# A change to a kernel

A Trainium2 kernel in raw Bass for eight cores. Each change is traced through the code before it is run; then its result is given, and at the end why.

## The inputs

From the reference program:

~~~python
D_MODEL = 2048
BATCH = 1
SEQ = 16384
DEPTH = 1
MIX_WIDTH = D_MODEL
A_HEAD_DIM = 128
A_WIDTH = MIX_WIDTH // 2
A_HEADS = A_WIDTH // A_HEAD_DIM
A_PATTERNS = ((128, 1), (512, 4), (2048, 16))
B_HEAD_DIM = 64
B_WIDTH = MIX_WIDTH - A_WIDTH
B_HEADS = B_WIDTH // B_HEAD_DIM
B_KV_HEADS = 2
B_GROUP = B_HEADS // B_KV_HEADS
B_KV_WIDTH = B_KV_HEADS * B_HEAD_DIM
B_WINDOW = 128
IN_WIDTH = 3 * A_WIDTH + B_WIDTH + 2 * B_KV_WIDTH
FF_MULTIPLE = 256
D_FF = ((8 * D_MODEL + 3 * FF_MULTIPLE - 1) // (3 * FF_MULTIPLE)) * FF_MULTIPLE
BLOCK = 128
ROPE_THETA = 10000.0
ALPHA = (2 * DEPTH) ** 0.25
BETA = (8 * DEPTH) ** -0.25
LN_EPS = 1e-5
RMS_EPS = 1e-6
kernel_name = "hymba_dilated_sinkswa_deepnorm_swiglu"
def setup_inputs(seed: int = 0) -> dict:
    key = jax.random.key(seed)
    ks = jax.random.split(key, 14)
    f32 = jnp.float32
    x = jax.random.normal(ks[0], (BATCH, SEQ, D_MODEL), f32)
    col_scale = jnp.asarray(np.concatenate([
        np.ones(2 * A_WIDTH, np.float32), np.full(A_WIDTH, BETA, np.float32),
        np.ones(B_WIDTH + B_KV_WIDTH, np.float32), np.full(B_KV_WIDTH, BETA, np.float32)]))
    w_in = jax.random.normal(ks[1], (DEPTH, D_MODEL, IN_WIDTH), f32) * (D_MODEL ** -0.5) * col_scale
    b_in = 0.02 * jax.random.normal(ks[2], (DEPTH, IN_WIDTH), f32)
    sinks = 0.5 * jax.random.normal(ks[3], (DEPTH, B_HEADS), f32)
    g_mix_a = 1.0 + 0.02 * jax.random.normal(ks[4], (DEPTH, A_WIDTH), f32)
    g_mix_b = 1.0 + 0.02 * jax.random.normal(ks[5], (DEPTH, B_WIDTH), f32)
    w_out = jax.random.normal(ks[6], (DEPTH, MIX_WIDTH, D_MODEL), f32) * (MIX_WIDTH ** -0.5) * BETA
    ln1_g = 1.0 + 0.02 * jax.random.normal(ks[7], (DEPTH, D_MODEL), f32)
    ln1_b = 0.02 * jax.random.normal(ks[8], (DEPTH, D_MODEL), f32)
    w_up = jax.random.normal(ks[9], (DEPTH, D_MODEL, 2 * D_FF), f32) * (D_MODEL ** -0.5) * BETA
    w_down = jax.random.normal(ks[10], (DEPTH, D_FF, D_MODEL), f32) * (D_FF ** -0.5) * BETA
    ln2_g = 1.0 + 0.02 * jax.random.normal(ks[11], (DEPTH, D_MODEL), f32)
    ln2_b = 0.02 * jax.random.normal(ks[12], (DEPTH, D_MODEL), f32)
    return {"x": x, "w_in": w_in, "b_in": b_in, "sinks": sinks, "g_mix_a": g_mix_a,
            "g_mix_b": g_mix_b, "w_out": w_out, "ln1_g": ln1_g, "ln1_b": ln1_b,
            "w_up": w_up, "w_down": w_down, "ln2_g": ln2_g, "ln2_b": ln2_b}
~~~

## The kernel

This version passes the check below. Parts that the changes do not touch are left out, as marked.

~~~python
import math
from contextlib import ExitStack
import numpy as np
import concourse.bass as bass
import concourse.mybir as mybir
from concourse.bass_utils import run_bass_kernel_spmd
F32 = mybir.dt.float32
BF16 = mybir.dt.bfloat16
AF = mybir.ActivationFunctionType
ALU = mybir.AluOpType
NCORES = 8
S = 16384
D = 2048
TOK = S // NCORES
KC = D // 128
# ... lines 16 to 21 left out
TS = 512
NT = TOK // TS
ROW = 1024
# ... lines 25 to 29 left out
    def wait_ge(self, sem, value):
        if value > self.passed.get(sem, 0):
            self.passed[sem] = value
            self.eng.wait_ge(sem, value)
# ... lines 34 to 42 left out
TILES = projection_tiles()
NO = {t: n for n, t in enumerate(TILES)}
TURNED = ("k0", "kh", "kb", "q", "k1")
# ... lines 46 to 52 left out
TURN_NO = running(TURNED)
# ... lines 54 to 57 left out
def slot_of(kind, a):
    if kind == "k0":
        return a, 1
    if kind in ("kh", "kb"):
        return 3, 2
    if kind in ("vh", "vb"):
        return 4, 2
    if kind == "q":
# ... lines 66 to 72 stand in the diff
def before_of(n):
    if n in TOGETHER:
        return -1
    return n - 6 if n in (12, 13) else n - 2 if n < 168 else 167
# ... lines 77 to 96 left out
def build(debug=False):
# ... lines 98 to 111 left out
    wout_d = dt("wout", [KC, 128, KC * 128], F32, kind="ExternalInput").ap()
# ... lines 113 to 124 left out
    with stack:
        ARENA_EL = 106400
        arena = stack.enter_context(nc.sbuf_tensor("arena", [128, ARENA_EL], BF16))
        PB = [stack.enter_context(nc.psum_tensor("pb%d" % i, [128, 512], F32)) for i in range(7)]
        PT = stack.enter_context(nc.psum_tensor("pt", [128, 1024], BF16))
        banks = [PB[i][:, :] for i in range(7)] + [PT[:, :].bitcast(F32)]
        def sem(name):
            return stack.enter_context(nc.semaphore(name))
        def sems(name, n):
            return [sem("%s%d" % (name, i)) for i in range(n)]
        def at(o, n, dty):
            nel = n * (2 if dty == F32 else 1)
            assert o + nel <= ARENA_EL, (o, nel)
            v = arena[:, o:o + nel]
            return v.bitcast(F32) if dty == F32 else v
        cur = {"o": 0}
        def take(n, dty):
            ap = at(cur["o"], n, dty)
            cur["o"] = (cur["o"] + n * (2 if dty == F32 else 1) + 15) // 16 * 16
            return ap
        def ring(n, dty, count):
            return [take(n, dty) for i in range(count)]
        cst = take(4 * 128, BF16)
        IDENT, PERMA, PERMB, ONES = (cst[:, i * 128:(i + 1) * 128] for i in range(4))
# ... lines 149 to 153 left out
        h_base = cur["o"]
# ... lines 155 to 158 left out
        o_rb = cur["o"]
        ropeB = ring(1024, F32, 4)
        xo = ring(KC * 512, BF16, 4)
        ropeA = ring(1024, F32, 4)
        o_w = cur["o"]
        wsl = ring(KC * 128, BF16, 5)
        t1 = ring(512, F32, 2)
        t2 = take(512, F32)
        o_bva = cur["o"]
        bva = take(1024, F32)
        kbh = take(128, BF16)
        vbh = take(128, BF16)
# ... lines 171 to 177 stand in the diff
        spill_k = [at(o_rb + 8192 + 2 * KC * 512 + i * 512, 512, BF16) for i in range(16)]
        spill_v = [at(o_w + i * 512, 512, BF16) for i in range(12)]
        spill_o = [at(o_h + 4096 + i * 512, 512, BF16) for i in range(8)]
        halo_x = at(o_h, 4 * KC * 512, BF16).rearrange("p (t k c) -> p t k c", t=4, k=KC)
        cur["o"] = o_h
        kTB = take(TOK, BF16)
        vTB = take(TOK, BF16)
        cur["o"] += 4096
        q4 = []
        for g in range(2):
            q4.append(take(4 * TOK, BF16))
            cur["o"] += 640 if g == 0 else 0
        vnat = take(17 * 128, BF16)
        pb4 = ring(512, BF16, 4)
        lsb4 = ring(512, F32, 2)
        maskB = take(3 * 512, BF16)
        cur["o"] = o_h
# ... lines 195 to 204 stand in the diff
        o_r8 = cur["o"]
        sq = ring(TS, BF16, 2)
        zb = ring(TS, BF16, 2)
        rs = ring(TS, F32, 2)
        acc = [[at(o_r8 + (2 * h + i) * ROW, TS, F32) for i in range(2)] for h in range(2)]
        o_wk = cur["o"]
        wk = ring(TS, F32, 4)
        o_sg = cur["o"]
        sg = ring(TS, F32, 2)
# ... lines 214 to 230 left out
        yt = [[at(o + c * TS, TS, BF16) for c in range(KC)] for o in yt_o]
        wo = [at(h_base + (12 + 2 * n) * ROW, KC * 128, BF16) for n in range(KC)]
        wv = [at(h_base + (20 + 4 * i) * ROW, KC * 256, BF16) for i in range(2)]
        o_z = o_x + 2 * KC * TS
        a11, a12, a21, a22 = (at(o_x + i * 4096, 4096, BF16) for i in range(4))
        s1, s2, s5 = (at(o_z + i * ROW, 4096, BF16) for i in (12, 8, 4))
        s6, s7 = a21, a12
        u1, u6 = (at(o_sg + i * ROW, 1024, BF16) for i in range(2))
        u3, u4, u7 = (at(o_xr + i * ROW, 1024, BF16) for i in range(3))
        c22 = [at(o_r8 + i * ROW, TS, F32) for i in range(2)]
# ... lines 241 to 247 stand in the diff
        maskA_in, maskB_in = sem("maskA_in"), sem("maskB_in")
        k0_out, v0_out, o_out = sems("k0_out", 4), sems("v0_out", 3), sems("o_out", 2)
        ysB_out, yro_out = sems("ysB_out", 2), sems("yro_out", 4)
        kT_in, v_in = sems("kT_in", 2), sems("v_in", 2)
        y_in, wo_in, xr_in = sems("y_in", 2), sems("wo_in", 4), sems("xr_in", 4)
        wk_out, wk_in, zd_out = sems("wk_out", 6), sems("wk_in", 4), sems("zd_out", 4)
        w2_in, wv_in, out_out = sems("w2_in", 3), sems("wv_in", 2), sem("out_out")
        acc_full, acc_act, acc_val = sem("acc_full"), sem("acc_act"), sem("acc_val")
        rot_full, rope_dve = sem("rot_full"), sem("rope_dve")
        vt_full, vt_copied, gmix_set, esink_set = sem("vt_full"), sem("vt_copied"), sem("gmix_set"), sem("esink_set")
        sb_full, sb_exp, sb_mask = sem("sb_full"), sem("sb_exp"), sem("sb_mask")
        ob_full, lb_sum, lb_inv, yb_set = sem("ob_full"), sem("lb_sum"), sem("lb_inv"), sem("yb_set")
# ... lines 260 to 265 stand in the diff
        m_full, copy_set, comb_set, us_set = (sem(n) for n in ("m_full", "copy_set", "comb_set", "us_set"))
        xs_dve, xs_pool, gate_set, h_set = (sem(n) for n in ("xs_dve", "xs_pool", "gate_set", "h_set"))
        dn_full, r_set, zz_set, zsq_set, acc_set = (sem(n) for n in ("dn_full", "r_set", "zz_set", "zsq_set", "acc_set"))
        cast_set, tot_full, ln2_dve, ln2_act, ln2_pool, mc_set = (
            sem(n) for n in ("cast_set", "tot_full", "ln2_dve", "ln2_act", "ln2_pool", "mc_set"))
        pe, act, dve, pool, sp = Prog(nc.tensor), Prog(nc.scalar), Prog(nc.vector), Prog(nc.gpsimd), Prog(nc.sync)
        scale_a, scale_b = 1.0 / math.sqrt(128.0), 1.0 / math.sqrt(64.0)
        def x_cols(half, tt, kc, lo, hi):
            if half == 0:
                return xh[tt][kc // 8][:, (kc % 8) * 512 + lo:(kc % 8) * 512 + hi]
            return xo[tt][:, kc * 512 + lo:kc * 512 + hi]
        def by_block(t, tt):
            return t.rearrange("p (b c i) -> p c b i", b=16, c=4)[:, tt, :, :]
        def by4(t):
            return t.rearrange("p (m a) -> p a m", a=4)
        def like(ap, dst):
            return ap if len(dst.shape) == 2 else ap.rearrange("p (a b) -> p a b", a=dst.shape[1])
        def turned_to(n):
# ... lines 284 to 286 left out
            if kind == "k1":
                return spill_o[(4 * a + b) % 8]
            if kind == "kh":
                return kbh
            if kind == "kb":
                return by_block(kTB, b)
# ... lines 293 to 299 stand in the diff
            kt = kT[h % 2]
            own, halo, blk = kt[:, TOK:2 * TOK], kt[:, 0:TOK], k1[h % 2]
            p2 = lambda j: own[:, 512 * k + 128 * j:512 * k + 128 * j + 128] if j >= 0 else halo[:, 512 * k + 384:512 * k + 512]
# ... lines 303 to 324 stand in the diff
            return yt[0][r // 4] if r % 4 == 0 else yro[(r - r // 4 - 1) % 4]
        def pe_turn(n):
            r = TURN_NO[n] - 1
            w = 128 if TILES[n][0] == "kh" else 512
            perm = PERMA if TILES[n][0] in ("k0", "k1") else PERMB
            pe.wait_ge(cst_in, 16)
            pe.wait_ge(acc_act, ACT_NO[n])
            if r >= 1:
                pe.wait_ge(rope_dve, 3 * r - 1)
            nc.tensor.matmul(banks[2][:, 0:w], perm, pre[r % 2][:, 0:w], start=True, stop=True).then_inc(rot_full, 1)
        def pe_tile(n):
# ... lines 336 to 338 left out
            if n == 169:
                pe.wait_ge(q_dve, 3)
# ... lines 341 to 345 left out
            if kind in VALUES:
# ... lines 347 to 354 left out
                for kc in range(KC):
                    ins = nc.tensor.matmul(pb, x_cols(half, tt, kc, s0, s0 + 128), w[:, kc * 512:(kc + 1) * 512],
                                           start=(kc == 0), stop=(kc == KC - 1))
                ins.then_inc(acc_full, 1)
            else:
                s, load = slot_of(kind, a)
                w = wsl[s]
                pe.wait_ge(w_in[s], 16 * load)
                for kc in range(KC):
# ... lines 364 to 375 left out
                    ins = nc.tensor.matmul(o, w[:, kc * 128:(kc + 1) * 128], x, start=(kc == 0), stop=(kc == KC - 1))
# ... lines 377 to 379 left out
        def pe_tiles_together():
            for half in range(2):
                pe.wait_ge(xh_in[1][half], 16)
                for n in TOGETHER:
                    kind, a, b = TILES[n]
                    s, load = slot_of(kind, a)
                    if half == 0:
                        pe.wait_ge(w_in[s], 16 * load)
                    for kc in range(8 * half, 8 * half + 8):
                        ins = nc.tensor.matmul(banks[bank_of(n)], wsl[s][:, kc * 128:(kc + 1) * 128],
# ... lines 390 to 396 left out
        def pe_turn_v():
            pe.wait_ge(acc_act, ACT_NO[NO["vb", 0, 3]])
            for i in range(3):
                if i:
                    pe.wait_ge(vt_copied, i)
                for j in range(min(8, 17 - 8 * i)):
                    b = 8 * i + j - 1
                    src = vbh if b < 0 else vTB[:, 128 * b:128 * b + 128]
                    ins = nc.tensor.transpose(PT[:, j * 128:(j + 1) * 128], src, IDENT)
                ins.then_inc(vt_full, 1)
        def pe_score_b(si):
            g, qb, prev = step_b(si)
            kb = qb - 1 if prev else qb
            qv = q4[g].rearrange("p (a w) -> p a w", w=512)
            pe.wait_ge(rope_dve, 3 * TURN_NO[NO["q", 4 * g + 3, 3]])
# ... lines 412 to 420 left out
        def pe_value_b(si):
            g, qb, prev = step_b(si)
            kb = qb - 1 if prev else qb
            pe.wait_ge(sb_mask, 2 * si + 2)
            if prev and si >= 2:
                pe.wait_ge(lb_sum, si // 2)
                pe.wait_ge(yb_set, si // 2)
            for e in range(2):
                v0 = (kb + 1) * 128 + 64 * e
                nc.tensor.matmul(PB[5][64 * e:64 * e + 64, :], vnat[:, v0:v0 + 64], pb4[(2 * si + e) % 4],
                                 start=prev, stop=not prev, skip_group_check=True)
            for e in range(2):
                ins = nc.tensor.matmul(PB[6][64 * e:64 * e + 64, :], ONES[:, 0:64], pb4[(2 * si + e) % 4],
                                       start=prev, stop=not prev, skip_group_check=True)
            ins.then_inc(ob_full, 1)
        def pe_query(r, lo, hi):
            h, k = r // 4, r % 4
            if lo == 0:
                s, load = slot_of("qa", h)
                pe.wait_ge(w_in[s], 16 * load)
                if r == 0:
                    pe.wait_ge(acc_act, ACT_NO[166])
                elif r == 1:
                    pe.wait_ge(acc_act, ACT_NO[169])
                else:
                    pe.wait_ge(q_dve, 4 * (r - 1) + 3)
            for kc in range(lo, hi):
                ins = nc.tensor.matmul(banks[0], wsl[h % 2][:, kc * 128:(kc + 1) * 128], x_cols(1, k, kc, 0, 512),
                                       start=(kc == 0), stop=(kc == KC - 1))
            if hi == KC:
                ins.then_inc(q_full, 1)
        def pe_score_a(u):
            r, i = u // 6, u % 6
# ... lines 454 to 503 stand in the diff
                pe.wait_ge(sqd_set, j // 2 + 1)
            elif t == 0:
                pe.wait_ge(sqa_set, j // 2 + 1)
            else:
# ... lines 508 to 510 left out
            elif j == 0 and t == 0:
                pe.wait_ge(q_dve, 4 * 31 + 3)
            elif j == 0 and t == 1:
                pe.wait_ge(sa_exp, 192)
# ... lines 515 to 517 left out
            nc.tensor.matmul(pb, ONES, src, start=(j % 8 == 0), stop=(j % 8 == 7)).then_inc(ss_full, 1)
# ... lines 519 to 522 left out
        def pe_stats(k):
# ... lines 524 to 526 left out
            if n == 0 and t == 0:
                pe.wait_ge(la_inv, 64)
                pe.wait_ge(ya_set, 32)
            elif n == 0 and t == 1:
                pe.wait_ge(sa_exp, 192)
# ... lines 532 to 534 left out
            nc.tensor.matmul(s1, ONES, sq[k % 2], start=(n == 0), stop=(n == KC - 1)).then_inc(st_full, 1)
# ... lines 536 to 541 left out
            w = wv[f] if g < 2 else w2[f % 2]
            return w[:, b * 1024:(b + 1) * 1024]
        def pe_out_part(t, n, lo, hi, begins, ends):
# ... lines 545 to 554 stand in the diff
                ins = nc.tensor.matmul(banks[n % 3], wo[n][:, kc * 128:(kc + 1) * 128], yt[t % 2][kc],
                                       start=(begins and kc == lo), stop=(ends and kc == hi - 1))
            if ends:
                ins.then_inc(o_full, 1)
        def pe_up(g, j):
            ba, bb, bc, bd = banks[0], banks[1], banks[2], banks[7]
# ... lines 561 to 594 left out
            for kc in range(8):
                ins = nc.tensor.matmul(pb, w[:, kc * 128:(kc + 1) * 128], x[:, kc * TS:(kc + 1) * TS],
# ... lines 597 to 606 left out
        def pe_down(p, i, n, h, lo, hi):
# ... lines 608 to 618 left out
            for fc in range(lo, hi):
                ins = nc.tensor.matmul(banks[i % 3], w[:, fc * 128:(fc + 1) * 128], hrow[fc][:, h * TS:(h + 1) * TS],
# ... lines 621 to 623 left out
        def pe_program():
# ... lines 625 to 644 left out
            for u in range(200):
                r, i = u // 6, u % 6
                if u < 192:
                    pe_score_a(u)
                    if u == 0:
                        pe_query(1, 0, 8)
                    if i in (0, 1) and r + 1 < 32:
# ... lines 652 to 670 stand in the diff
                        pe_out_part(t, n, 0, 8, False, True)
                    else:
                        pe_out_part(t, n, 0, KC, True, True)
# ... lines 674 to 699 left out
        def act_evict(n):
# ... lines 701 to 705 left out
            act.wait_ge(acc_full, n + 1)
            if kind in TURNED:
                r = TURN_NO[n] - 1
                dst = pre[r % 2][:, 0:w]
                if r >= 2:
                    act.wait_ge(rot_full, r - 1)
                    act.wait_ge(rope_dve, 3 * (r - 2) + 1)
            else:
                dst = vbh if kind == "vh" else by_block(vTB, b)
            nc.scalar.activation(out=dst, in_=like(src, dst), func=AF.Identity, bias=binb[:, ch:ch + 1],
                                 scale=1.0).then_inc(acc_act, 1)
        def act_exp_b(si):
            for e in range(2):
# ... lines 719 to 722 left out
                nc.scalar.activation(out=pb4[s % 4], in_=sB[s % 3], func=AF.Exp, scale=scale_b).then_inc(sb_exp, 1)
        def act_inverse_b(b):
            l_ = lsb4[b % 2]
            act.wait_ge(lb_sum, b + 1)
            nc.scalar.activation(out=l_, in_=l_, func=AF.Ln).then_inc(lb_inv, 1)
# ... lines 728 to 746 stand in the diff
            c = CH_ORDER[j]
            if t == 0:
                dst = first_sq[j % 8]
                if j < 8:
                    act.wait_ge(y_in[0], 16)
                    act.wait_ge(q_full, 28)
                    act.wait_ge(q_dve, 4 * 31 if j >= 4 else 4 * 28)
                else:
                    act.wait_ge(ya_set, 4 * c + 1)
                    act.wait_ge(ss_full, j - 7)
            else:
                dst = rq[j % 2]
                act.wait_ge(y_in[t % 2], 16 if t == 1 else 16 * (t // 2 + 1))
                act.wait_ge(ss_full, 16 * t + j - 1)
            nc.scalar.activation(out=dst, in_=yt[t % 2][c], func=AF.Square).then_inc(sqa_set, 1)
        def act_root(t, g):
# ... lines 763 to 766 left out
            else:
                act.wait_ge(q_dve, 128)
            nc.scalar.activation(out=rs[g], in_=banks[0] if t == 0 else banks[7], func=AF.Ln, bias=1024.0 * RMS_EPS,
                                 scale=1.0).then_inc(rt_set, 1)
            act.wait_ge(rt_set, e + 1)
            nc.scalar.activation(out=rs[g], in_=rs[g], func=AF.Exp, scale=-0.5).then_inc(rt_set, 1)
# ... lines 773 to 794 left out
        def act_ln1(t, n):
            k, (s, use) = 16 * t + n, ln1_slot(t, n)
            act.wait_ge(ln1_dve, 2 * k + 2)
            if t < 2:
                nc.scalar.activation(out=xt[t][n], in_=wk2[s], func=AF.Identity, bias=lnp[:, 1, n:n + 1],
                                     scale=lnp[:, 0, n:n + 1]).then_inc(x_set, 1)
            nc.scalar.dma_start(out=x1s_d[n, :, t * TS:(t + 1) * TS], in_=wk2[s]).then_inc(wk_out[s], 16)
        def act_up_copy(g, i):
            src, dst = ((banks[0], c22[g % 2]), (banks[1], m2s), (banks[2], c11))[i]
# ... lines 804 to 826 left out
        def act_residual(j):
# ... lines 828 to 830 left out
            nc.scalar.activation(out=xr[k % 4], in_=xr[k % 4], func=AF.Identity, bias=lnp[:, 1, n:n + 1],
                                 scale=lnp[:, 0, n:n + 1]).then_inc(r_set, 1)
        def act_reload(j):
# ... lines 834 to 836 left out
            nc.scalar.activation(out=xt[t % 2][n], in_=wk[j % 4], func=AF.Identity, bias=lnp[:, 1, n:n + 1],
                                 scale=lnp[:, 0, n:n + 1]).then_inc(x_set, 1)
# ... lines 839 to 868 left out
        def act_ln2(m):
# ... lines 870 to 872 left out
            nc.scalar.activation(out=z, in_=z, func=AF.Identity, bias=lnp[:, 3, n:n + 1],
                                 scale=lnp[:, 2, n:n + 1]).then_inc(ln2_act, 1)
            act.wait_ge(ln2_act, m + 1)
            nc.scalar.dma_start(out=outT_d[n, :, t * TS:(t + 1) * TS], in_=z).then_inc(wk_out[m % 4], 16)
        def act_tail_copies(h):
            act.wait_ge(fin_act, 3 * (6 + h) + 3)
            act.wait_ge(dn_full, 62)
            for i in range(2):
                nc.scalar.copy(out=mc[h][i], in_=stat_banks(h)[i]).then_inc(mc_set, 1)
        def act_tail(h, n):
# ... lines 883 to 887 left out
            nc.scalar.activation(out=z, in_=z, func=AF.Identity, bias=lnp[:, 3, n:n + 1],
                                 scale=lnp[:, 2, n:n + 1]).then_inc(ln2_act, 1)
        def act_program():
# ... lines 891 to 893 left out
            nc.scalar.activation(out=esink, in_=esink, func=AF.Exp).then_inc(esink_set, 1)
            act_evict(NO["kh", 0, 0])
            act_evict(NO["vh", 0, 0])
            for k in range(104):
# ... lines 898 to 900 left out
                    act_exp_b(si)
                    if si and si % 2 == 0:
                        act_inverse_b(si // 2 - 1)
# ... lines 904 to 914 stand in the diff
                        act_square(0, j)
                if u == ROOT_B:
                    act_root(0, 1)
# ... lines 918 to 1015 left out
        def dve_value(n):
            kind, g, m = TILES[n]
            c = 16 * g + m
            if kind == "v0":
                dst = spill_v[c % 12]
                dve.wait_ge(v0_out[c // 4 % 3], 64 * (c // 12))
            else:
                dst = spill_o[c % 8]
# ... lines 1024 to 1028 left out
        def dve_mask_b(si):
            g, qb, prev = step_b(si)
            mi = (2 if qb == 0 else 1) if prev else 0
# ... lines 1032 to 1037 left out
        def dve_sums_b(b):
            g, l_ = b // 16, lsb4[b % 2]
# ... lines 1040 to 1044 left out
        def dve_finish_b(b):
            g, qb, l_ = b // 16, b % 16, lsb4[b % 2]
# ... lines 1047 to 1050 left out
        def dve_query(r, part):
# ... lines 1052 to 1055 left out
            if part == 0:
# ... lines 1057 to 1063 left out
                nc.vector.scalar_tensor_tensor(out=b_[0:64, :], in0=qb_[64:128, :], scalar=bias[64:128], in1=sn[64:128, :],
                                               op0=ALU.add, op1=ALU.mult).then_inc(q_dve, 1)
            elif part == 1:
                nc.vector.scalar_tensor_tensor(out=b_[64:128, :], in0=qb_[0:64, :], scalar=bias[0:64], in1=sn[0:64, :],
                                               op0=ALU.add, op1=ALU.mult).then_inc(q_dve, 1)
            else:
                if r < 3:
                    dve.wait_ge(ob_full, 64)
                else:
                    dve.wait_ge(sa_full, 6 * (r - 2))
                dve.wait_ge(q_dve, 4 * r + 3)
                nc.vector.tensor_tensor(out=qr[r % 3], in0=a_, in1=b_, op=ALU.subtract).then_inc(q_dve, 1)
        def dve_turn_k(h, c):
# ... lines 1077 to 1079 left out
            else:
                dve.wait_ge(sa_full, 24 * (h - 1))
            src = kT[h % 2]
            if c == 0:
                nc.vector.tensor_copy(out=k1[h % 2][:, 0:128].rearrange("p (c i) -> p c i", c=4),
                                      in_=src[:, 0:TOK].rearrange("p (c w) -> p c w", c=4)[:, :, 480:512]).then_inc(k1_set, 1)
            nc.vector.tensor_copy(out=k1[h % 2][:, 128:].rearrange("p (b c i) -> p c b i", b=16, c=4)[:, c, :, :],
                                  in_=src[:, TOK + 512 * c:TOK + 512 * c + 512].rearrange("p (b i) -> p b i",
                                                                                          b=16)).then_inc(k1_set, 1)
        def dve_mask_a(u):
            i, k = u % 6, u // 6 % 4
# ... lines 1091 to 1104 stand in the diff
                dve.wait_ge(y_in[0], 16)
                dve.wait_ge(q_full, 28)
                dve.wait_ge(q_dve, 4 * 31 if j >= 4 else 4 * 28)
            else:
                dve.wait_ge(ya_set, 4 * c + 1)
                dve.wait_ge(ss_full, j - 7)
            nc.vector.tensor_tensor(out=first_sq[j % 8], in0=yt[0][c], in1=yt[0][c], op=ALU.mult).then_inc(sqd_set, 1)
        def dve_scale(t, i):
# ... lines 1113 to 1116 left out
            nc.vector.scalar_tensor_tensor(out=yt[t % 2][c], in0=yt[t % 2][c], scalar=gmix[:, c:c + 1], in1=rs[g],
                                           op0=ALU.mult, op1=ALU.mult).then_inc(sc_set, 1)
        def dve_out(k):
            dve.wait_ge(xr_in[k % 4], 16 * (k // 4 + 1))
            dve.wait_ge(o_full, k + 1)
            nc.vector.scalar_tensor_tensor(out=z_of(k // KC, k % KC), in0=xr[k % 4], scalar=ALPHA, in1=banks[k % KC % 3], op0=ALU.mult,
                                           op1=ALU.add).then_inc(z_set, 1)
        def dve_finish(c, scratch):
# ... lines 1125 to 1129 left out
            nc.vector.tensor_scalar(out=mu, in0=mu, scalar1=1.0 / D, scalar2=None, op0=ALU.mult).then_inc(fin_dve, 1)
# ... lines 1131 to 1176 left out
        def dve_weights(g, i):
            b11, b12, b21, b22 = (up_block(g, b) for b in range(4))
            dst, x, y, op, product = ((u1, b11, b22, ALU.add, 1), (u6, b11, b12, ALU.add, 4), (u7, b21, b22, ALU.add, 5),
# ... lines 1180 to 1262 left out
        def dve_program():
# ... lines 1264 to 1298 left out
            for u in range(200):
                r, i = u // 6, u % 6
                h, k = r // 4, r % 4
                if u < 192:
                    dve_mask_a(u)
                    if k >= 2 and i in (0, 1) and h + 1 < 8:
# ... lines 1305 to 1313 stand in the diff
                        dve_square(j)
                    if SQ_A[j] == u:
                        dve_square(8 + j)
                for j in range(16):
# ... lines 1318 to 1399 left out
        def pool_w(ch, s):
            nc.gpsimd.dma_start(out=wsl[s], in_=win_d[ch]).then_inc(w_in[s], 16)
        def pool_y(t, lo, hi):
            dst = at(yt_o[t % 2] + lo * TS, (hi - lo) * TS, BF16).rearrange("p (c w) -> p c w", w=TS)
            nc.gpsimd.dma_start(out=dst, in_=ys_d[lo:hi, :, t * TS:(t + 1) * TS].rearrange("c p w -> p c w")).then_inc(y_in[t % 2], 16)
        def pool_xh(tt, i):
            nc.gpsimd.dma_start(out=xh[tt][i], in_=xT_d[0, tt, :, i * KC * 256:(i + 1) * KC * 256]).then_inc(xh_in[tt][i], 16)
        def pool_rope_a(half, tt):
# ... lines 1408 to 1413 stand in the diff
            pool.wait_ge(x_set, 32)
            pool.wait_ge(ln1_dve, 64 if i == 0 else 72)
            for q in range(4):
                v = slice(q * 1024, (q + 1) * 1024)
                if i == 2:
                    pool.wait_ge(xs_pool, 4)
                nc.gpsimd.tensor_tensor(out=dst[:, v], in0=x[:, v], in1=y[:, v], op=op).then_inc(xs_pool, 1)
        def pool_program():
# ... lines 1422 to 1437 left out
            pool.wait_ge(acc_full, NO["k0", 7, 3] + 1)
# ... lines 1439 to 1452 left out
            pool.wait_ge(acc_full, NO["vh", 0, 0] + 1)
# ... lines 1454 to 1458 left out
            pool.wait_ge(acc_full, NO["kb", 0, 3] + 1)
            pool_w(19, 3)
            pool.wait_ge(acc_full, NO["vb", 0, 3] + 1)
            pool_w(20, 4)
            pool.wait_ge(acc_full, NO["q", 0, 3] + 1)
            pool_w(21, 0)
            pool.wait_ge(acc_full, NO["q", 1, 3] + 1)
            pool_w(22, 1)
            pool.wait_ge(acc_full, NO["q", 4, 3] + 1)
            pool_w(23, 4)
            pool.wait_ge(acc_full, NO["q", 6, 3] + 1)
            nc.gpsimd.dma_start(out=vw_w, in_=wva_d[0]).then_inc(vww_in, 16)
            pool.wait_ge(rope_dve, 3 * TURN_NO[NO["q", 7, 3]])
            nc.gpsimd.dma_start(out=vw_rb, in_=wva_d[1]).then_inc(vrb_in, 16)
            pool_w(8, 4)
            pool.wait_ge(acc_full, NO["v1", 0, 15] + 1)
            for i in range(1, 5):
                pool_w(8 + i, i - 1)
            pool.wait_ge(acc_full, NO["k1", 0, 3] + 1)
# ... lines 1478 to 1510 stand in the diff
                pool.wait_ge(o_full, 16 * (t - 1))
                pool_y(t, 0, 16)
            pool_x_sums(0)
            pool_x_sums(1)
# ... lines 1515 to 1612 left out
        def sp_program():
# ... lines 1614 to 1649 left out
                    sp.wait_ge(sb_exp, 128)
                    sp_keys(0)
            for n in (167, 168, 169):
# ... lines 1653 to 1659 stand in the diff
                    if r == 0:
                        sp.wait_ge(ysB_out[1], 16)
                        sp.wait_ge(ob_full, 64)
                    sp_values(r // 4 + 1)
                if u == 177:
                    sp.wait_ge(q_dve, 4 * 30)
# ... lines 1666 to 1697 left out
        def sp_store_y(r):
            c = r - r // 4 - 1
            sp.wait_ge(ya_set, r + 1)
            nc.sync.dma_start(out=ys_d[r // 4, :, 512 * (r % 4):512 * (r % 4) + 512], in_=y0_of(r)).then_inc(yro_out[c % 4], 16)
# ... lines 1702 to 1719 left out
def _masks(core):
    z = lambda c: np.where(c, 1.0, 0.0).astype(np.float32)
    p = np.arange(128)[:, None]
    f = np.arange(128)[None, :]
    nat = 4 * (np.arange(128) % 32) + np.arange(128) // 32
    kn = nat[:, None]
    cat = lambda *ms: np.concatenate(ms, 1)
# ... lines 1727 to 1739 stand in the diff
    mb = cat(*([cb] * 4 + [pb] * 4 + [off(pb)] * 4))
    return np.ascontiguousarray(ma), np.ascontiguousarray(mb)
def _consts():
# ... lines 1743 to 1747 left out
    return np.concatenate([np.eye(128, dtype=np.float32), pa, pb, np.ones((128, 128), np.float32)], 1)
def prepare_inputs(x, w_in, b_in, sinks, g_mix_a, g_mix_b, w_out, ln1_g, ln1_b, w_up, w_down, ln2_g, ln2_b):
# ... lines 1750 to 1752 left out
    w_in = np.asarray(w_in, f)[0]
# ... lines 1754 to 1759 left out
    pair = [np.concatenate([64 * j + np.arange(64), 64 * (8 + j) + np.arange(64)]) for j in range(8)]
# ... lines 1761 to 1797 left out
        m.update(xT=xT, xres=xres, ropeA=con(rA), ropeB=con(rB), ropeBh=con(_rope_tables(tail, 64, 2)), maskA=ma, maskB=mb)
# ... lines 1799 to 1815 left out
~~~

## The check

Each version is built for the chip and then run in the instruction-level simulator with its race detector on. The run must end, and the outputs must be finite and agree with the reference within bounds. A version can fail by a data race, a semaphore race, a deadlock, NaN or inf, wrong values, a read of memory that it has not written, or a refusal by the build. The simulator fills memory that was never written with NaN and refuses most reads of bytes that still belong to an earlier tile.

## Change 1, to the kernel above

~~~diff
--- before.py
+++ after.py
@@ -66,7 +66,7 @@
         return Q_SLOT[a]
     if kind == "k1":
         return K_SLOT[a]
-    return a % 2, 6 + a // 2
+    return (7 + a, 2 - a) if a < 2 else (a % 2, 5 + a // 2)
 TOGETHER = (8, 9, 10, 11)
 def bank_of(n):
     return 3 + n - 8 if n in TOGETHER else n % 2 if n < 168 else 1 - n % 2
@@ -171,7 +171,7 @@
         yro = ring(512, BF16, 4)
         o_h = cur["o"]
         xh = [[take(KC * 256, BF16) for i in range(2)] for t_ in range(4)]
-        wsl += [at(o_rb + i * 2048, 2048, BF16) for i in range(3)]
+        wsl += [at(o_rb + i * 2048, 2048, BF16) for i in range(4)]
         vw_rb = at(o_rb, KC * 512, BF16)
         vw_x3 = at(o_rb + 8192 + 3 * KC * 512, KC * 512, BF16)
         vw_w = at(o_w, KC * 512, BF16)
@@ -195,10 +195,13 @@
         kT = ring(2 * TOK, BF16, 2)
         vblk = ring(69 * 128, BF16, 2)
         qr = ring(512, BF16, 3)
-        pba = ring(512, BF16, 5)
+        p6 = take(6 * 512, BF16)
+        pba = [p6[:, i * 512:(i + 1) * 512] for i in range(6)]
         lsb = ring(512, F32, 2)
         k1 = [take(17 * 128, BF16), at(o_bva, 17 * 128, BF16)]
         maskA = at(o_w + 2 * KC * 128, 12 * 512, BF16)
+        qa = [at(h_base + i * 512, 512, BF16) for i in range(2)]
+        psum = [[at(h_base + 1024 + (3 * i + j) * 512, 512, BF16) for j in range(3)] for i in range(2)]
         cur["o"] = h_base + FC * ROW
         o_xr = cur["o"]
         xr = ring(TS, F32, 4)
@@ -241,7 +244,7 @@
         m2s, c11 = (at(o_r8 + i * ROW, TS, F32) for i in (2, 3))
         g21 = xr[3]
         zrow = [at(h_base + i * ROW, TS, F32) for i in range(12)]
-        w_in, xh_in, xo_in = sems("w_in", 8), [sems("xh_in%d_" % t, 2) for t in range(4)], sems("xo_in", 4)
+        w_in, xh_in, xo_in = sems("w_in", 9), [sems("xh_in%d_" % t, 2) for t in range(4)], sems("xo_in", 4)
         ropeA_in, ropeB_in = sems("ropeA_in", 4), sems("ropeB_in", 4)
         cst_in, binb_in, bva_in, small_in = sem("cst_in"), sem("binb_in"), sem("bva_in"), sem("small_in")
         vx3_in, vrb_in, vww_in = sem("vx3_in"), sem("vrb_in"), sem("vww_in")
@@ -260,6 +263,7 @@
         q_full, q_dve, k1_set = sem("q_full"), sem("q_dve"), sem("k1_set")
         sa_full, sa_exp, sa_mask, pv_full = sem("sa_full"), sem("sa_exp"), sem("sa_mask"), sem("pv_full")
         la_inv, ya_set = sem("la_inv"), sem("ya_set")
+        qa_set, ps_set, l_full = sem("qa_set"), sem("ps_set"), sem("l_full")
         sqa_set, sqd_set, ss_full, rt_set, sc_set = (sem(n) for n in ("sqa_set", "sqd_set", "ss_full", "rt_set", "sc_set"))
         o_full, z_set, st_set, st_full = (sem(n) for n in ("o_full", "z_set", "st_set", "st_full"))
         fin_dve, fin_act, ln1_dve, x_set = (sem(n) for n in ("fin_dve", "fin_act", "ln1_dve", "x_set"))
@@ -293,7 +297,8 @@
             c0 = (a % 4) * TOK + b * 512
             return q4[a // 4][:, c0:c0 + 512]
         sB = [banks[3], banks[4], banks[7]]
-        OLA = [(banks[5], banks[6]), (banks[1], banks[2])]
+        sA = [banks[3], banks[4], banks[2], banks[7]]
+        OA, LA = [banks[5], banks[1]], banks[6]
         def segments(u):
             r, i = u // 6, u % 6
             h, k = r // 4, r % 4
@@ -303,22 +308,18 @@
             p3 = lambda t, a: by4(t[:, 512 * k:512 * k + 512])[:, a, :]
             p1 = lambda b: blk[:, 128 * (b + 1):128 * (b + 2)]
             if i == 0:
-                segs = [(p2(j), 17 + 4 * k + j, 256 * j, 256, ("c", 128 * j)) for j in (0, 1)]
-                return segs, [("h", 2, 0, 2, 0, 256), ("h", 2, 1, 2, 128, 256)]
+                return [(p2(-1), 33 + k, 0, 128, ("c", 0)), (p2(0), 17 + 4 * k, 128, 256, ("c", 0)),
+                        (p2(1), 17 + 4 * k + 1, 384, 128, ("c", 128))]
             if i == 1:
-                segs = [(p2(2), 17 + 4 * k + 2, 0, 256, ("c", 256)), (p2(3), 17 + 4 * k + 3, 256, 128, ("c", 384)),
-                        (p2(-1), 33 + k, 384, 128, ("c", 0))]
-                return segs, [("h", 2, 0, 2, 256, 256), ("f", 128, 128, None, 384, 128), ("f", 384, 128, None, 0, 128)]
+                return [(p2(1), 17 + 4 * k + 1, 0, 128, ("c", 256)), (p2(2), 17 + 4 * k + 2, 128, 256, ("c", 256)),
+                        (p2(3), 17 + 4 * k + 3, 384, 128, ("c", 384))]
             if i in (2, 3):
                 v0 = (37 if i == 2 else 53) + 4 * k
-                segs = [(p3(halo if i == 2 else own, a), v0 + a, 128 * a, 128, ("a", a)) for a in range(4)]
-                return segs, [("a", None, None, None, 0, 512)]
-            if i == 4:
-                segs = [(p1(b), b + 1, 64 * b, 64, ("c", 32 * b)) for b in range(8)]
-                return segs, [("h", 8, 0, 8, 0, 256), ("h", 8, 1, 8, 32, 256)]
-            segs = [(p1(b), b + 1, 64 * (b - 8), 64, ("c", 32 * b)) for b in range(8, 15)]
-            segs += [(p1(15), 16, 448, 32, ("c", 480)), (p1(-1), 0, 480, 32, ("c", 0))]
-            return segs, [("h", 8, 0, 8, 256, 256), ("h", 8, 1, 7, 288, 224), ("f", 480, 32, None, 0, 32)]
+                return [(p3(halo if i == 2 else own, a), v0 + a, 128 * a, 128, ("a", a)) for a in range(4)]
+            b0 = 0 if i == 4 else 8
+            segs = [(p1(b0 - 1), b0, 0, 32, ("c", 32 * b0))]
+            segs += [(p1(b), b + 1, 32 + 64 * (b - b0), 64, ("c", 32 * b)) for b in range(b0, b0 + 7)]
+            return segs + [(p1(b0 + 7), b0 + 8, 480, 32, ("c", 32 * (b0 + 7)))]
         def query_view(t, where, n):
             return by4(t)[:, where[1], :] if where[0] == "a" else t[:, where[1]:where[1] + n]
         def y0_of(r):
@@ -454,50 +455,49 @@
             h = r // 4
             pe.wait_ge(kT_in[h % 2], 16 * (h // 2 + 1))
             pe.wait_ge(q_dve, 4 * r + 4)
+            if i in (2, 3):
+                pe.wait_ge(qa_set, r + 1)
             if i >= 4:
                 pe.wait_ge(k1_set, 5 * (h + 1))
-            if u < 3:
+            if u == 2:
+                pe.wait_ge(rope_dve, 3 * TURN_NO[169])
+            elif u < 4:
                 pe.wait_ge(sb_exp, 128)
             else:
-                pe.wait_ge(sa_exp, u - 2)
-            segs = segments(u)[0]
+                pe.wait_ge(sa_exp, u - 3)
+            segs = segments(u)
             for j, (keys, vi, o, n, where) in enumerate(segs):
-                ins = nc.tensor.matmul(sB[u % 3][:, o:o + n], keys, query_view(qr[r % 3], where, n), start=(j == 0),
-                                       stop=(j == len(segs) - 1), skip_group_check=True)
+                q = qa[r % 2][:, 128 * where[1]:128 * where[1] + 128] if where[0] == "a" else query_view(qr[r % 3], where, n)
+                ins = nc.tensor.matmul(sA[u % 4][:, o:o + n], keys, q, start=(j == 0), stop=(j == len(segs) - 1),
+                                       skip_group_check=True)
             ins.then_inc(sa_full, 1)
         def pe_value_a(u):
             r, i = u // 6, u % 6
             h = r // 4
-            (ob, lb), p_ = OLA[r % 2], pba[u % 5]
+            ob, p_ = OA[r % 2], pba[i]
             pe.wait_ge(sa_mask, u + 1)
             pe.wait_ge(v_in[h % 2], 176 * (h // 2 + 1))
             if i == 0 and r == 0:
-                pe.wait_ge(lb_sum, 32)
                 pe.wait_ge(yb_set, 32)
             elif i == 0 and r == 1:
                 pe.wait_ge(acc_act, ACT_NO[169])
-                pe.wait_ge(rope_dve, 3 * TURN_NO[169])
             elif i == 0:
-                pe.wait_ge(la_inv, 2 * (r - 2) + 1)
                 pe.wait_ge(ya_set, r - 1)
-            segs, ones = segments(u)
+            segs = segments(u)
             v_ = vblk[h % 2]
             for j, (keys, vi, o, n, where) in enumerate(segs):
-                nc.tensor.matmul(query_view(ob, where, n), v_[:, vi * 128:(vi + 1) * 128], p_[:, o:o + n],
-                                 start=(i == 0 and j == 0), stop=(i == 5 and j == len(segs) - 1), skip_group_check=True)
-            for j, (kind, x, y, z, o, n) in enumerate(ones):
-                out = lb[:, o:o + n]
-                if kind == "h":
-                    rhs = p_.rearrange("p (s h m) -> p h s m", s=x, h=2)[:, y, 0:z, :]
-                    out = out.rearrange("p (s m) -> p s m", m=256 // x)
-                elif kind == "f":
-                    rhs = p_[:, x:x + y]
-                else:
-                    rhs = p_.rearrange("p (a m) -> p a m", a=4)
-                    out = by4(lb)
-                ins = nc.tensor.matmul(out, ONES, rhs, start=(i == 0 and j == 0),
-                                       stop=(i == 5 and j == len(ones) - 1), skip_group_check=True)
+                ins = nc.tensor.matmul(query_view(ob, where, n), v_[:, vi * 128:(vi + 1) * 128], p_[:, o:o + n],
+                                       start=(i == 0 and j == 0), stop=(i == 5 and j == len(segs) - 1), skip_group_check=True)
             ins.then_inc(pv_full, 1)
+        def pe_sums_a(r):
+            pe.wait_ge(ps_set, 3 * r + 3)
+            if r:
+                pe.wait_ge(la_inv, 2 * (r - 1) + 1)
+            else:
+                pe.wait_ge(lb_sum, 32)
+            for j in range(3):
+                ins = nc.tensor.matmul(LA, ONES, psum[r % 2][j], start=(j == 0), stop=(j == 2))
+            ins.then_inc(l_full, 1)
         def pe_square_sum(t, j):
             pb = banks[0] if t == 0 else banks[7]
             if t == 0 and j % 2:
@@ -545,10 +545,12 @@
             k = 16 * t + n
             pe.wait_ge(wo_in[n // 4], 64)
             pe.wait_ge(sc_set, 16 * t + (8 if lo == 8 else 16))
-            if begins and k < 3:
+            if begins and k == 0:
                 pe.wait_ge(rt_set, 4)
-                pe.wait_ge(la_inv, 64)
+            elif begins and k == 1:
                 pe.wait_ge(ya_set, 32)
+            elif begins and k == 2:
+                pe.wait_ge(sa_exp, 192)
             elif begins:
                 pe.wait_ge(z_set, k - 2 if n else k)
             for kc in range(lo, hi):
@@ -652,19 +654,23 @@
                         pe_query(r + 1, 8 + 4 * i, 12 + 4 * i)
                     if i == 5 and r + 2 < 32:
                         pe_query(r + 2, 0, 8)
-                    if u >= 2:
-                        pe_value_a(u - 2)
+                    if u >= 3:
+                        pe_value_a(u - 3)
+                    if i == 3 and r:
+                        pe_sums_a(r - 1)
                 if u == 191:
-                    pe_value_a(190)
-                    pe_value_a(191)
+                    for v in (189, 190, 191):
+                        pe_value_a(v)
                 for j in range(8):
                     if SQ_A[j] == u - 1:
                         pe_square_sum(0, 8 + j)
                 if u == TOTALS_B:
                     for j in range(8):
                         pe_square_sum(0, j)
-            for n in range(3):
-                pe_out_part(0, n, 8, KC, True, False)
+            pe_out_part(0, 2, 8, KC, True, False)
+            pe_out_part(0, 0, 8, KC, True, False)
+            pe_sums_a(31)
+            pe_out_part(0, 1, 8, KC, True, False)
             for t in range(NT):
                 for n in range(KC):
                     if t == 0 and n < 3:
@@ -728,19 +734,26 @@
             act.wait_ge(lb_inv, 2 * b + 1)
             nc.scalar.activation(out=l_, in_=l_, func=AF.Exp, scale=-1.0).then_inc(lb_inv, 1)
         def act_exp_a(u):
+            r, i = u // 6, u % 6
             act.wait_ge(sa_full, u + 1)
-            if u < 5:
+            if u < 6:
                 act.wait_ge(ob_full, 64)
                 act.wait_ge(yb_set, 32)
             else:
-                act.wait_ge(pv_full, u - 4)
-            nc.scalar.activation(out=pba[u % 5], in_=sB[u % 3], func=AF.Exp, scale=scale_a).then_inc(sa_exp, 1)
+                act.wait_ge(pv_full, u - 5)
+                act.wait_ge(ps_set, 3 * (r - 1) + i // 2 + 1)
+            nc.scalar.activation(out=pba[i], in_=sA[u % 4], func=AF.Exp, scale=scale_a).then_inc(sa_exp, 1)
+        def act_query_a(r):
+            act.wait_ge(q_dve, 4 * r + 4)
+            if r >= 2:
+                act.wait_ge(sa_full, 6 * (r - 2) + 4)
+            nc.scalar.copy(out=qa[r % 2].rearrange("p (a m) -> p a m", a=4), in_=by4(qr[r % 3])).then_inc(qa_set, 1)
         def act_inverse_a(r):
             l_ = lsb[r % 2]
-            act.wait_ge(pv_full, 6 * r + 6)
+            act.wait_ge(l_full, r + 1)
             if r >= 2:
                 act.wait_ge(ya_set, r - 1)
-            nc.scalar.activation(out=l_, in_=OLA[r % 2][1], func=AF.Ln).then_inc(la_inv, 1)
+            nc.scalar.activation(out=l_, in_=LA, func=AF.Ln).then_inc(la_inv, 1)
             act.wait_ge(la_inv, 2 * r + 1)
             nc.scalar.activation(out=l_, in_=l_, func=AF.Exp, scale=-1.0).then_inc(la_inv, 1)
         def act_square(t, j):
@@ -904,11 +917,15 @@
                 if FIRST_B[k + 1] == STEPS_B and ATT_B[k]:
                     act_inverse_b(31)
             for u in range(200):
+                if u == 0:
+                    act_query_a(0)
                 if u < 192:
                     act_exp_a(u)
-                if u >= 8 and u % 6 == 2 and u < 192:
+                if u >= 6 and u % 6 == 4 and u < 192:
                     act_inverse_a(u // 6 - 1)
-                if u == 191:
+                if u % 6 == 5 and u < 186:
+                    act_query_a(u // 6 + 1)
+                if u == 195:
                     act_inverse_a(31)
                 for j in range(0, 8, 2):
                     if SQ_B[j] == u:
@@ -1091,14 +1108,14 @@
             mi = i if i < 4 else 4 + 4 * (i - 4) + k
             dve.wait_ge(maskA_in, 16)
             dve.wait_ge(sa_exp, u + 1)
-            nc.vector.tensor_tensor(out=pba[u % 5], in0=pba[u % 5], in1=maskA[:, mi * 512:(mi + 1) * 512],
+            nc.vector.tensor_tensor(out=pba[i], in0=pba[i], in1=maskA[:, mi * 512:(mi + 1) * 512],
                                     op=ALU.mult).then_inc(sa_mask, 1)
         def dve_product(r):
             c = r - r // 4 - 1
             if r % 4 and c >= 4:
                 dve.wait_ge(yro_out[c % 4], 16 * (c // 4))
             dve.wait_ge(la_inv, 2 * r + 2)
-            nc.vector.tensor_tensor(out=y0_of(r), in0=OLA[r % 2][0], in1=lsb[r % 2], op=ALU.mult).then_inc(ya_set, 1)
+            nc.vector.tensor_tensor(out=y0_of(r), in0=OA[r % 2], in1=lsb[r % 2], op=ALU.mult).then_inc(ya_set, 1)
         def dve_square(j):
             c = CH_ORDER[j]
             if j < 8:
@@ -1305,9 +1322,9 @@
                         dve_turn_k(h + 1, 2 * (k - 2) + i)
                     if i in (1, 2, 3) and r + 1 < 32:
                         dve_query(r + 1, i - 1)
-                    if i == 3 and r:
+                    if i == 5 and r:
                         dve_product(r - 1)
-                if u == 191:
+                if u == 195:
                     dve_product(31)
                 for j in range(1, 8, 2):
                     if SQ_B[j] == u:
@@ -1408,6 +1425,20 @@
             nc.gpsimd.dma_start(out=ropeA[tt], in_=ropeA_d[half, tt]).then_inc(ropeA_in[tt], 16)
         def pool_xo(tt):
             nc.gpsimd.dma_start(out=xo[tt], in_=xT_d[1, tt]).then_inc(xo_in[tt], 16)
+        def pool_sums_a(r, j):
+            pool.wait_ge(sa_mask, 6 * r + 2 * j + 2)
+            if r == 1 and j == 0:
+                pool.wait_ge(rope_dve, 3 * TURN_NO[169])
+                pool.wait_ge(rot_full, TURN_NO[169])
+            elif r >= 2:
+                pool.wait_ge(l_full, r - 1)
+            dst, two = psum[r % 2][(0, 2, 1)[j]], p6[:, 1024 * j:1024 * j + 1024]
+            if j == 1:
+                pair, dst = two.rearrange("p (t a m) -> p t a m", t=2, a=4), by4(dst)
+            else:
+                w = 128 if j == 0 else 32
+                pair, dst = two.rearrange("p (n t w) -> p t n w", t=2, w=w), dst.rearrange("p (n w) -> p n w", w=w)
+            nc.gpsimd.tensor_tensor(out=dst, in0=pair[:, 0, :, :], in1=pair[:, 1, :, :], op=ALU.add).then_inc(ps_set, 1)
         WK_ALL = [16 * c for c in (22, 22, 21, 21)]
         def pool_x_sums(i):
             dst, x, y, op = x_sum(i)
@@ -1478,33 +1509,43 @@
             pool_w(13, 4)
             pool.wait_ge(acc_full, NO["k1", 1, 3] + 1)
             pool_w(14, 0)
+            pool_w(0, 7)
+            pool_w(1, 8)
             pool.wait_ge(acc_full, NO["k1", 2, 3] + 1)
             pool_w(15, 1)
             pool.wait_ge(acc_full, NO["k1", 5, 3] + 1)
             nc.gpsimd.dma_start(out=maskA, in_=maskA_d).then_inc(maskA_in, 16)
-            pool.wait_ge(acc_full, NO["k1", 6, 3] + 1)
-            pool_w(0, 0)
-            pool.wait_ge(acc_full, NO["k1", 7, 3] + 1)
-            pool_w(1, 1)
             for g in range(2):
                 pool.wait_ge(ysB_out[g], 16)
-            pool_y(0, 8, 16)
-            for h in range(6):
-                pool.wait_ge(q_full, 4 * h + 4)
-                pool_w(h + 2, h % 2)
-            for q in range(4):
-                pool.wait_ge(q_full, 29 + q)
-                if q == 2:
-                    pool.wait_ge(sa_full, 180)
-                if q == 3:
-                    pool.wait_ge(q_dve, 128)
-                    pool.wait_ge(sa_mask, 192)
-                    pool.wait_ge(sa_full, 192)
-                    for h in range(8):
-                        pool.wait_ge(yro_out[3 * h % 4], 16 * (3 * h // 4 + 1))
-                    pool_y(1, 0, 16)
-                for n in range(4 * q, 4 * q + 4):
-                    nc.gpsimd.dma_start(out=wo[n], in_=wout_d[n]).then_inc(wo_in[q], 16)
+            for r in range(32):
+                pool_sums_a(r, 0)
+                pool_sums_a(r, 1)
+                if r == 0:
+                    for h in (2, 3):
+                        pool.wait_ge(acc_full, NO["k1", h + 4, 3] + 1)
+                        pool_w(h, h % 2)
+                if r == 6:
+                    pool.wait_ge(q_full, 8)
+                    pool_y(0, 8, 16)
+                if r % 4 == 2 and 10 <= r < 26:
+                    pool.wait_ge(q_full, r + 2)
+                    pool_w(r // 4 + 2, r // 4 % 2)
+                pool_sums_a(r, 2)
+                if 28 <= r < 31:
+                    q = r - 28
+                    pool.wait_ge(q_full, 29 + q)
+                    if q == 2:
+                        pool.wait_ge(sa_full, 180)
+                    for n in range(4 * q, 4 * q + 4):
+                        nc.gpsimd.dma_start(out=wo[n], in_=wout_d[n]).then_inc(wo_in[q], 16)
+            pool.wait_ge(q_dve, 128)
+            pool.wait_ge(sa_mask, 192)
+            pool.wait_ge(sa_full, 192)
+            for h in range(8):
+                pool.wait_ge(yro_out[3 * h % 4], 16 * (3 * h // 4 + 1))
+            pool_y(1, 0, 16)
+            for n in range(12, 16):
+                nc.gpsimd.dma_start(out=wo[n], in_=wout_d[n]).then_inc(wo_in[3], 16)
             for t in (2, 3):
                 for c in range(24):
                     pool.wait_ge(yro_out[c % 4], 16 * (c // 4 + 1))
@@ -1653,7 +1694,7 @@
                 sp_store_keys(n)
             for u in range(192):
                 r, i = u // 6, u % 6
-                if i == 3 and r and (r - 1) % 4:
+                if i == 5 and r and (r - 1) % 4:
                     sp_store_y(r - 1)
                 if r % 4 == 0 and i == 3 and r < 28:
                     sp_keys(r // 4 + 1)
@@ -1727,13 +1768,13 @@
     off = lambda m: m if core > 0 else np.zeros_like(m)
     cur, prev = z(p <= f), z(p >= f)
     halo = off(prev)
-    tiles = [cat(cur, prev, cur, prev), cat(cur, prev, cur, halo), cat(halo, halo, halo, halo), cat(cur, cur, cur, cur)]
+    tiles = [cat(halo, cur, prev, cur), cat(prev, cur, prev, cur), cat(halo, halo, halo, halo), cat(cur, cur, cur, cur)]
     first, second = [], []
     for k in range(4):
         qn = 4 * np.arange(32)[None, :] + k
         c1, p1 = z(kn <= qn), z(kn >= qn)
-        first.append(cat(*([c1, p1] * 8)))
-        second.append(cat(*([c1, p1] * 7 + [c1, off(p1)])))
+        first.append(cat(off(p1), c1, *([p1, c1] * 7)))
+        second.append(cat(*([p1, c1] * 8)))
     ma = cat(*(tiles + first + second))
     qn = nat[None, :]
     cb, pb = z(kn <= qn), z(kn > qn)
~~~

### Trace

1. The hunks in order:
- `slot_of`: query weights 0 and 1 go to slots (7, load 2) and (8, load 1); a>=2 stays at (a%2, 5+a//2).
- `wsl` gains slot 8 at o_rb+6144; `w_in` has 9 semaphores.
- `p6` has six probability tiles (pba had five); `lsb` and `k1[0]` move up 512 elements; `qa` and `psum` lie at h_base..h_base+4096.
- Semaphores `qa_set`, `ps_set`, `l_full`.
- `sA` is banks 3, 4, 2, 7; `OA` is 5, 1; `LA` is 6.
- `segments`, the masks and both score and value loops are reordered; `pe_sums_a`, `act_query_a`, `pool_sums_a` are new.
- The first waits in `pe_out_part`, and the tail order, change; inverse and product 31 move to u=195.
- The Pool loads are spread through a row loop; the SP store moves to i=5.

2. Weight slots. `k0` uses (a, 1), so slot 7 was loaded once and `pool_w(0, 7)` is load 2; slot 8 is load 1. For a=2 the result is slot 0, load 6, the count the old a=0 had, so the numbers agree. Slots 7 and 8 are o_rb+4096..8192, inside `vw_rb`. Their load waits for `NO["k1", 1, 3] + 1`. The tile order itself is not printed; slots 0..3 being refilled once v1 group 0 is done, and k1 ending at 169, fit v1 before k1. `pool_y(0, 8, 16)` now waits `q_full` 8, when rows 0..7 have read both slots. At r=10, 14, 18, 22 the waits are `q_full` 12, 16, 20, 24 and the loads 4, 5, 6, 7 into 0, 1, 0, 1: each slot's former four rows are finished.

3. Space. From o_rb: ropeB 8192, xo 32768, ropeA 8192, wsl 10240, t1 2048, t2 1024, bva 2048, kbh and vbh 256, yro 2048, giving o_h = o_rb+66816. `wo[0]` at h_base+12288 waits only for row 28's query, which fits xo[0] at o_rb+8192, so o_rb = h_base+4096 and qa plus psum end exactly there. Attention A: kT 8192, vblk 17664, qr 1536, p6 3072, lsb 2048, k1 2176 = 34688. The end is h_base+105600 elements, against 106400 (212800 bytes). So h_base may be at most 800. cst is 512; the next five lines are left out. Their visible uses (biases, 16 gains, sinks, four 16-wide norm vectors, all F32) come to roughly 256 padded elements, so 768. It appears to fit by about 64 bytes; the exact sum is unprinted.

4. Overlap with the B phase. p6 is o_h+27392..30464, over pb4 and lsb4[0]. The first six exps wait `ob_full` 64 and `yb_set` 32, so those readers are finished. lsb[0] lies over lsb4[1], lsb[1] over maskB; both are written far later, behind `l_full`. k1[0] begins at 32512 in maskB's tail; its writer and the maskB reader are both DVE, and the mask reads are known complete before that write through `ob_full` 64, for which DVE waited. That overlap only shrank.

5. Scores. u=0: segments 0..128 halo with query 0, 128..384 key 0 with queries 0 and 1, 384..512 key 1. The order halo, cur, prev, cur equals the new mask. i=1 gives prev, cur, prev, cur. i=4: 32 + 7*64 = 480, then 32; mask off(p1), c1, p1, c1... matches; i=5 begins with p1(7), value index 8. The last key is p1(15), index 16. One `start` per bank, then disjoint columns: the PSUM page of the Trainium skill says clear bits overwrite, so these are right.

6. Score banks. Bank 2 at u=2: could a rope rotation still be read there? `rope_dve` at 3*TURN_NO[169] closes it. Bank 7 at u=3 is behind `sb_exp` 128. At u=100, `sa_exp` 97 means exp 96 is done, the last user of that bank.

7. qa. `act_query_a(r)` waits `q_dve` 4r+4 and, for reuse, `sa_full` 6(r-2)+4, after row r-2's i=3. qr has a new reader; does its rewrite wait for it? `sa_full` 6(r-2) includes row r-3's i=2 score, which waited for that `qa_set`. Ordered. Row 31's copy is made at u=185.

8. Sums. j=0 adds pairs of 128, j=1 adds the two residue tiles into natural order through `by4`, j=2 adds pairs of 32: each query column gets its six terms once. Operands are SBUF, legal for GpSimd. psum reuse waits `l_full` r-1, so sums r-2 were read. psum[1] at r=1 waits `rope_dve` and `rot_full`, evidently for `pre`. Does anything live sit under qa[0] or psum[0]? Lines 155-158 are left out; no printed line shows such a use.

9. p6 reuse: exp u waits `pv_full` u-5 and `ps_set` 3(r-1)+i//2+1, Pool's j order. Both readers have finished.

10. Output banks. Value row r>=2 waits `ya_set` r-1; r=1 waits the evictions. LA at row r waits `la_inv` 2(r-1)+1. Product r waits `la_inv` 2r+2; is the value sum complete? `pe_sums_a(r)` is issued after value 6r+5, and the TensorE page says matmuls complete in program order, so `l_full` covers it.

11. Cycles, middle trip r=10: PE 63 runs sums 9 (needs mask 59), ACT 64 inverse 9, DVE 65 product 9, ACT 65 query 11 (DVE part 2 at 63). Each refers back. Pool's `q_full` 12 at r=10 comes from PE at u=60, 61, which needs none of Pool's later sums.

12. Tail. PE runs out part 2 (`sa_exp` 192, `sc_set` 8), part 0 (`rt_set` 4), then sums 31. ACT's inverse 31 and DVE's product 31 at u=195 wait on that. Could they stand before the producers of `rt_set` 4 or the first eight scales? If group A's squares or root came at u>=195, this would be a cycle. SQ_A, ROOT_A and the scale schedule are left out. Sixteen scales in a loop ending at 199 suggest roots earlier than 195; the move from 191 to 195 goes the right way. No printed line shows a cycle.

13. After the tail: bank 1 waits `ya_set` 32, bank 2 `sa_exp` 192. zrow may cover psum; `o_full` 1 comes after sums 31 on PE. Wo group 3 follows `q_dve` 128, which implies `q_full` 32.

14. Weighing: no fault is met on printed lines. The likeliest failures would be a deadlock in the tail, then space. The riskiest new access is product 31's place behind `pe_sums_a(31)`, closed by `act.wait_ge(l_full, r + 1)` for data, though its schedule constants are unseen. A pass is forecast.

Verdict before the run: it passes the check (chance of passing: 75 in 100).

### Result

The version failed with a data race.

~~~text
RaceCondition: Single-core race (core 0)
WRITE(arena) without proper synchronization with prior op READ(arena) which is PE instruction #3293, but this WRITE is only synchronized with PE instructions through #3268. The current op is SDMA packets on SWDGE queue 0 (qPoolDynamic) engines 0,1,2,3,4,5,6,7,8,9,10,11,12,13,14,15 (#60 on engine 0).
Prior Instruction I-3918 :  PE Matmult out=[dt.float32@pb0_set:[[512, 128], [1, 512]]] in=[dt.bfloat16@arena_set+29424:[[106400, 128], [1, 512]], dt.bfloat16@arena_set+54000:[[106400, 128], [1, 128]]] start_tensor_calc=True stop_tensor_calc=False tile_size=(128, 128) tile_position=(0, 0) 
Current Instruction I-27013 :  PL DMACopy out=[dt.bfloat16@arena_set+54000:[[106400, 128], [1, 2048]]] in=[dt.float32@win_set+524288:[[2048, 128], [1, 2048]]] queue=qPoolDynamic mode=Copy oob_is_err=True cce_op=AluOpType.bypass single_packet=False ant_dge_precooked=False  update:S[w_in0]+=16
~~~

## Trying a fix

The write is `pool_w(2, 0)`: 524288 is two `win_d` channels, and 54000 is `wsl[0]`. The read is PE #3293, using `wsl[0]` with `xo[2]` (29424) into bank 0: `pe_query(2, 0, 8)`. Before that load, Pool's `sa_mask` 4 covers PE through score 3, #3268. Value 0, score 4, value 1 and score 5 add 3 + 9 + 3 + 9 matmuls, so row 2's query starts at #3293. `pe_query` waits on `w_in[s]`, but its unchanged matmul reads `wsl[h % 2]`; the changed `slot_of` return moved weights 0 and 1 to slots 7 and 8. Rows 0 to 7 thus also read the wrong weights. The matmul must take its slot from `slot_of`. Delaying the load would leave wrong values. No other printed query read hardcodes the slot.

~~~diff
--- before.py
+++ after.py
@@ -447,5 +447,5 @@
                     pe.wait_ge(q_dve, 4 * (r - 1) + 3)
             for kc in range(lo, hi):
-                ins = nc.tensor.matmul(banks[0], wsl[h % 2][:, kc * 128:(kc + 1) * 128], x_cols(1, k, kc, 0, 512),
+                ins = nc.tensor.matmul(banks[0], wsl[slot_of("qa", h)[0]][:, kc * 128:(kc + 1) * 128], x_cols(1, k, kc, 0, 512),
                                        start=(kc == 0), stop=(kc == KC - 1))
             if hi == KC:
~~~

Rows 0 to 7 now read slots 7 and 8, whose loads `w_in` already covers; later rows keep slots 0 and 1, reloaded behind `q_full` 12, 16, 20 and 24. Calling `slot_of` inside the loop also serves the parts with `lo` above 0. No count or space changes. The new reads last until `q_full` 8, where `pool_y(0, 8, 16)` waits. Remaining risks are the unprinted buffers under `qa` and `psum`, and the tail's schedule constants. A pass is likelier than not. Chance of passing: 80 in 100.

The patched version passed the check.

The pass confirms that `pe_query` read the wrong slot: taking it from `slot_of` removes the reported race and leaves every value within bounds. The patch cures the fault with no added order and gives up nothing of the change. One correction: "later rows keep slots 0 and 1, reloaded behind `q_full` 12, 16, 20 and 24" holds for heads 4 to 7; heads 2 and 3 load behind `acc_full`. The patched version was not run on a chip.

## Why change 1 failed

The rule is the code's own: a matmul has to read the slot whose `w_in` it waited on, because both the load and the refill are timed for that slot. Before the change `slot_of` returned `a % 2`, equal to `h % 2`, and each refill waited for `q_full` 4h+4.

A chip would be harmed regardless of timing: until the refills land, slots 0 and 1 hold channels 14 and 15. That run was not made.

The trace in hindsight. Step 2 went wrong: "`q_full` 8, when rows 0..7 have read both slots". It assumed that PE reads the slot `slot_of` returns, and compared load counts without opening the reader. `pe_query` is printed in full, with its operand below `s, load = slot_of("qa", h)`. Setting h=0 shows the wait and the read on different slots. Step 1's "stays" is also wrong for a>=2: the slot stays, but the load number drops from `6 + a // 2` to `5 + a // 2`, as step 2 then uses it.

The refills of slots 0 and 1 with channels 2 and 3 were also passed over. Step 2 mentions slot 0, load 6, for a=2, but not that Pool issues it in row 0 behind `acc_full` and the first two row-0 sums, with no `q_full` wait, where it formerly waited for `q_full` 4. With the operand mended, that earlier load is safe.

Step 3's headroom was a little off. With `o_w` at 54000, o_rb is 4848, so the end, o_rb+66816+34688, is 106352: 48 elements, or 96 bytes, are spare rather than about 64.

Step 14 named product 31 as the riskiest access, and no fault was reported there. Its "no fault is met on printed lines" was false, since `pe_query` and the row-0 refill are both printed.

To carry over. When a change moves a buffer to another ring slot through a helper, list every user of that ring and check that each takes its index from the helper, the compute operand as well as the wait; then check any refill whose wait was loosened against those reads.
